# Adaptive-norm shift and scale columns: half of the weight reduction moved from the Vector engine to the PE, with five staging buffers

A Trainium2 kernel in raw Bass, reviewed for correctness before it was run.

## The reference

~~~python
import jax, jax.numpy as jnp
from jax import lax
import numpy as np
D_MODEL = 1024
BATCH = 1
SEQ = 512
DEPTH = 1
CHUNK = 64
CONV_W = D_MODEL
CONV_A_K = 3
LRU_W = D_MODEL
LRU_HEADS = 8
LRU_BW = LRU_W // LRU_HEADS
CONV_B_K = 4
LRU_C = 8.0
D_FF = 4 * D_MODEL
N_MOD = 6
N_IN = 3 * CONV_W + 2 * LRU_W + 2 * D_MODEL
EPS = 1e-6
SPLITS = (CONV_W, 2 * CONV_W, 3 * CONV_W, 3 * CONV_W + LRU_W,
          3 * CONV_W + 2 * LRU_W, 3 * CONV_W + 2 * LRU_W + D_MODEL)
kernel_name = "hybrid_shortconv_rglru_sandwich_adaln"
def rms_norm(x, g):
    xf = x.astype(jnp.float32)
    y = xf * lax.rsqrt(jnp.mean(xf * xf, axis=-1, keepdims=True) + EPS)
    return (y * g.astype(jnp.float32)).astype(x.dtype)
def causal_dwconv(x, w, b):
    k_w = w.shape[0]
    s = x.shape[1]
    xp = jnp.pad(x, ((0, 0), (k_w - 1, 0), (0, 0)))
    y = b
    for k in range(k_w):
        y = y + xp[:, k:k + s, :] * w[k]
    return y
def block_diag_linear(x, w, b):
    bsz, s, _ = x.shape
    xh = x.reshape(bsz, s, LRU_HEADS, LRU_BW)
    y = jnp.einsum("bshi,hij->bshj", xh, w).reshape(bsz, s, LRU_W)
    return y + b
def _lin_combine(left, right):
    a1, b1 = left
    a2, b2 = right
    return a1 * a2, a2 * b1 + b2
def chunked_linear_scan(a, b):
    bsz, s, w = a.shape
    n = s // CHUNK
    a_c = a.reshape(bsz, n, CHUNK, w)
    b_c = b.reshape(bsz, n, CHUNK, w)
    a_cum, h_loc = lax.associative_scan(_lin_combine, (a_c, b_c), axis=2)
    def step(h_prev, inp):
        a_k, h_k = inp
        h_full = h_k + a_k * h_prev[:, None, :]
        return h_full[:, -1, :], h_full
    h0 = jnp.zeros((bsz, w), a.dtype)
    _, hs = lax.scan(step, h0, (jnp.swapaxes(a_cum, 0, 1), jnp.swapaxes(h_loc, 0, 1)))
    return jnp.swapaxes(hs, 0, 1).reshape(bsz, s, w)
def rg_lru(x, w_r, b_r, w_i, b_i, lam):
    xf = x.astype(jnp.float32)
    r = jax.nn.sigmoid(block_diag_linear(xf, w_r.astype(jnp.float32), b_r.astype(jnp.float32)))
    i = jax.nn.sigmoid(block_diag_linear(xf, w_i.astype(jnp.float32), b_i.astype(jnp.float32)))
    log_a = -LRU_C * r * jax.nn.softplus(-lam.astype(jnp.float32))
    a = jnp.exp(log_a)
    mult = jnp.sqrt(-jnp.expm1(2.0 * log_a))
    h = chunked_linear_scan(a, mult * (i * xf))
    return h.astype(x.dtype)
def hybrid_mixer(h, w_in, conv_a_w, conv_a_b, w_a_out, conv_b_w, conv_b_b,
                 w_gate_r, b_gate_r, w_gate_i, b_gate_i, lru_lambda, w_b_out, w_o):
    proj = h @ w_in
    b_a, c_a, v_a, x_b, g_b, u_a, u_b = jnp.split(proj, SPLITS, axis=-1)
    y_a = b_a * causal_dwconv(c_a * v_a, conv_a_w, conv_a_b)
    x_b = causal_dwconv(x_b, conv_b_w, conv_b_b)
    y_b = rg_lru(x_b, w_gate_r, b_gate_r, w_gate_i, b_gate_i, lru_lambda) * jax.nn.gelu(g_b)
    m = jax.nn.sigmoid(u_a) * (y_a @ w_a_out) + jax.nn.sigmoid(u_b) * (y_b @ w_b_out)
    return m @ w_o
def sq_relu_mlp(h, w_up, w_down):
    return jnp.square(jax.nn.relu(h @ w_up)) @ w_down
def setup_inputs(seed: int = 0) -> dict:
    key = jax.random.key(seed)
    ks = jax.random.split(key, 24)
    L, D = DEPTH, D_MODEL
    f32 = jnp.float32
    def nrm(k, shape, scale):
        return jax.random.normal(k, shape, f32) * scale
    u = jax.random.uniform(ks[15], (L, LRU_W), f32, 0.9, 0.999)
    return {
        "x": nrm(ks[0], (BATCH, SEQ, D), 1.0),
        "c": nrm(ks[1], (BATCH, D), 1.0),
        "w_mod": nrm(ks[2], (L, D, N_MOD * D), 0.5 * D ** -0.5),
        "b_mod": nrm(ks[3], (L, N_MOD * D), 0.02),
        "g_pre_mix": 1.0 + nrm(ks[4], (L, D), 0.02),
        "g_post_mix": 1.0 + nrm(ks[5], (L, D), 0.02),
        "w_in": nrm(ks[6], (L, D, N_IN), D ** -0.5),
        "conv_a_w": nrm(ks[7], (L, CONV_A_K, CONV_W), CONV_A_K ** -0.5),
        "conv_a_b": nrm(ks[8], (L, CONV_W), 0.02),
        "w_a_out": nrm(ks[9], (L, CONV_W, D), CONV_W ** -0.5),
        "conv_b_w": nrm(ks[10], (L, CONV_B_K, LRU_W), CONV_B_K ** -0.5),
        "conv_b_b": nrm(ks[11], (L, LRU_W), 0.02),
        "w_gate_r": nrm(ks[12], (L, LRU_HEADS, LRU_BW, LRU_BW), LRU_BW ** -0.5),
        "b_gate_r": nrm(ks[13], (L, LRU_W), 0.02),
        "w_gate_i": nrm(ks[14], (L, LRU_HEADS, LRU_BW, LRU_BW), LRU_BW ** -0.5),
        "b_gate_i": nrm(ks[16], (L, LRU_W), 0.02),
        "lru_lambda": jnp.log(u) - jnp.log1p(-u),
        "w_b_out": nrm(ks[17], (L, LRU_W, D), LRU_W ** -0.5),
        "w_o": nrm(ks[18], (L, D, D), D ** -0.5),
        "g_pre_mlp": 1.0 + nrm(ks[19], (L, D), 0.02),
        "g_post_mlp": 1.0 + nrm(ks[20], (L, D), 0.02),
        "w_mlp_up": nrm(ks[21], (L, D, D_FF), D ** -0.5),
        "w_mlp_down": nrm(ks[22], (L, D_FF, D), D_FF ** -0.5),
    }
def reference(x, c, w_mod, b_mod, g_pre_mix, g_post_mix, w_in, conv_a_w, conv_a_b,
              w_a_out, conv_b_w, conv_b_b, w_gate_r, b_gate_r, w_gate_i, b_gate_i,
              lru_lambda, w_b_out, w_o, g_pre_mlp, g_post_mlp, w_mlp_up, w_mlp_down):
    c_act = jax.nn.silu(c)
    for l in range(DEPTH):
        mod = (c_act @ w_mod[l] + b_mod[l])[:, None, :]
        sh_m, sc_m, gt_m, sh_f, sc_f, gt_f = jnp.split(mod, N_MOD, axis=-1)
        h = rms_norm(x, g_pre_mix[l]) * (1.0 + sc_m) + sh_m
        y = hybrid_mixer(h, w_in[l], conv_a_w[l], conv_a_b[l], w_a_out[l],
                         conv_b_w[l], conv_b_b[l], w_gate_r[l], b_gate_r[l],
                         w_gate_i[l], b_gate_i[l], lru_lambda[l], w_b_out[l], w_o[l])
        x = x + gt_m * rms_norm(y, g_post_mix[l])
        h = rms_norm(x, g_pre_mlp[l]) * (1.0 + sc_f) + sh_f
        y = sq_relu_mlp(h, w_mlp_up[l], w_mlp_down[l])
        x = x + gt_f * rms_norm(y, g_post_mlp[l])
    return x
_drawn_inputs = setup_inputs
def setup_inputs(seed=0):
    import zlib
    import numpy as np
    out = dict(_drawn_inputs(seed))
    spreads = {}
    factors = {'g_pre_mix': 5.911,
     'g_post_mix': 8.0,
     'conv_a_b': 64.0,
     'conv_b_b': 64.0,
     'b_gate_r': 200.0,
     'b_gate_i': 200.0,
     'g_pre_mlp': 28.139,
     'g_post_mlp': 104.964}
    for name, (base, spread) in spreads.items():
        noise = np.random.default_rng([zlib.crc32(name.encode()), seed]).standard_normal(out[name].shape)
        drawn = base * np.exp(spread * noise) if base else spread * noise
        out[name] = __import__('jax').numpy.asarray(drawn.astype(out[name].dtype))
    for name, factor in factors.items():
        out[name] = (out[name] * factor).astype(out[name].dtype)
    return out
~~~

## The kernel before

This version passed the check below.

Parts that the change does not touch are left out, as marked.

~~~python
import concourse.bass as bass
from concourse import mybir
from contextlib import ExitStack
def hybrid_layer_kernel(nc, x, c, w_mod, b_mod, g_pre_mix, g_post_mix, w_in, conv_a_w, conv_a_b,
                        w_a_out, conv_b_w, conv_b_b, w_gate_r, b_gate_r, w_gate_i, b_gate_i,
                        lru_lambda, w_b_out, w_o, g_pre_mlp, g_post_mlp, w_mlp_up, w_mlp_down, out):
    f32 = mybir.dt.float32
    f32r = mybir.dt.float32r
    ALU = mybir.AluOpType
    ACT = mybir.ActivationFunctionType
    AX = mybir.AxisListType
    ds = bass.ds
    P = 128
    SEQ, D = x.shape[1], x.shape[2]
    NB = D // P
    TB = SEQ // P
    FB = w_mlp_up.shape[2] // P
    HALF = D // 2
    KA, KB = conv_a_w.shape[1], conv_b_w.shape[1]
    EPS = 1e-6
    LRU_C = 8.0
    RING = 4
    U_GATE, U_BOUT, U_WO, U_UP = 4 * NB, 8 * NB, 9 * NB, 10 * NB
    U_DOWN = U_UP + FB
# ... lines 25 to 33 left out
    COL_B, COL_C, COL_V, COL_XB, COL_G, COL_UA, COL_UB = [j * D for j in range(7)]
    ctx = ExitStack()
    with ctx:
        def sem(name):
            return ctx.enter_context(nc.semaphore(name))
        def sb(name, shape, dt=f32):
            return ctx.enter_context(nc.sbuf_tensor(name, shape, dt))
# ... lines 41 to 54 left out
        KIB = 1024
        ROW = SEQ * 4
# ... lines 57 to 60 left out
        arena = ctx.enter_context(nc.sbuf_tensor("arena", [P, arena_bytes // 4], f32))
        O_XS, O_HT, O_YA, O_YB, O_RING, O_RAW, O_HM, O_MB, O_MR, O_GS = [
            base + KIB * k for k in (0, 16, 48, 80, 112, 144, 160, 176, 192, 200)]
        def at(name, shape, off, dt=f32):
            return nc.alloc_sbuf_tensor_at(name, shape, dt, offset=off)
        xs = at("xs", [P, TB, D], O_XS)
# ... lines 67 to 79 left out
        h2_lo = at("h2_lo", [P, NB, SEQ], O_YB + 16 * KIB, f32r)
        w_hi = at("w_hi", [P, RING, D], O_RING, f32r)
        w_lo = at("w_lo", [P, RING, D], O_RING + 16 * KIB, f32r)
        raw = at("raw", [P, RING, D], O_RAW)
        xnt = at("xnt", [P, NB, SEQ], O_HM)
        hm = at("hm", [P, NB, SEQ], O_HM)
        modb = at("modb", [P, 4 * D], O_MB)
        modb_lo = at("modb_lo", [P, 4 * D], O_MB, f32r)
        modb_hi = at("modb_hi", [P, HALF], O_XS + (NB - 1) * ROW, f32r)
        modb_hi_last = at("modb_hi_last", [P, HALF], O_HT, f32r)
        modraw = at("modraw", [P, 2, 2, HALF], O_MR)
        g_bc = at("g_bc", [P, 2, D], O_MR)
        gel = at("gel", [P, SEQ], O_GS)
        sig_a = at("sig_a", [P, SEQ], O_GS + ROW)
        picked = at("picked", [P, HALF // P, P], O_GS)[:, :, :]
        M0_BUFS = 3
        mod0_raw = at("mod0_raw", [P, M0_BUFS, NB // 2, 2, 2 * P], O_YB)
        mod0 = at("mod0", [P, 2, D], O_YB + 24 * KIB)
        vrows = at("vrows", [P, P], O_MB)
        crows = at("crows", [NB, P], O_MB + KIB)
        raw0 = at("raw0", [P, RING, D], O_YA)
        w0_hi = at("w0_hi", [P, RING, D], O_XS, f32r)
        w0_lo = at("w0_lo", [P, RING, D], O_MB, f32r)
        xc, xc_hi, xc_lo, c_sb, ca, r_t, i_t, t_t, a_t, q_t = [
            at(nm, [P, SEQ], O_YB + ROW * k, f32r if nm in ("xc_hi", "xc_lo") else f32)
            for k, nm in enumerate("xc xc_hi xc_lo c_sb ca r_t i_t t_t a_t q_t".split())]
        g_hi = at("g_hi", [P, 2, P], O_YB + 20 * KIB, f32r)
        g_lo = at("g_lo", [P, 2, P], O_YB + 21 * KIB, f32r)
        graw = at("graw", [P, 2, P], O_YB + 22 * KIB)
        xbp = at("xbp", [P, KB - 1 + SEQ], O_YB + 25 * KIB)
        cvp = at("cvp", [P, KA - 1 + SEQ], O_YB + 28 * KIB)
        y1 = at("y1", [P, D], O_HM)
# ... lines 112 to 120 left out
        ps = ctx.enter_context(nc.psum_tensor("ps", [P, 8, HALF], f32))
        B_R, B_I, B_T0, B_T1 = 4, 5, 6, 7
        C_GX, C_GM, C_AW, C_AB, C_BW = 0, NB, 2 * NB, (2 + KA) * NB, (3 + KA) * NB
        C_BB = C_BW + KB * NB
        C_BR, C_BI, C_LAM = C_BB + NB, C_BB + 2 * NB, C_BB + 3 * NB
        C_BS, C_BC = C_LAM + NB, C_LAM + 2 * NB
        NCOL = C_BC + NB
        vectors = [(C_GX, g_pre_mix[0]), (C_GM, g_pre_mlp[0]), (C_AB, conv_a_b[0]),
                   (C_BB, conv_b_b[0]), (C_BR, b_gate_r[0]), (C_BI, b_gate_i[0]), (C_LAM, lru_lambda[0]),
                   (C_BS, b_mod[0, 0:D]), (C_BC, b_mod[0, D:2 * D])]
        vectors = [(off, vec.rearrange("(b p) -> b p", p=P)) for off, vec in vectors]
        vectors += [(C_AW, conv_a_w[0].rearrange("k (b p) -> (k b) p", p=P)),
                    (C_BW, conv_b_w[0].rearrange("k (b p) -> (k b) p", p=P))]
        c_in = sem("c_in")
        vec_in = sem("vec_in")
        vec_pool_in = sem("vec_pool_in")
        xr_in0 = sem("xr_in0")
        xr_in1 = sem("xr_in1")
        xr_in2 = sem("xr_in2")
        xr_in3 = sem("xr_in3")
        mod0_in0 = sem("mod0_in0")
        mod0_in1 = sem("mod0_in1")
        mod0_in2 = sem("mod0_in2")
        raw0a_in = sem("raw0a_in")
        raw0b_in = sem("raw0b_in")
        raw0c_in = sem("raw0c_in")
        raw_in0 = sem("raw_in0")
        raw_in1 = sem("raw_in1")
        raw_in2 = sem("raw_in2")
        raw_in3 = sem("raw_in3")
        graw_in = sem("graw_in")
        modraw_in0 = sem("modraw_in0")
        modraw_in1 = sem("modraw_in1")
        bmod_in = sem("bmod_in")
        gbc_in = sem("gbc_in")
        out_done = sem("out_done")
        loads_begun = sem("loads_begun")
        const_ready = sem("const_ready")
        zeromb_ready = sem("zeromb_ready")
# ... lines 160 to 240 left out
        h2_f32_dve = sem("h2_f32_dve")
        h2_hi_ready = sem("h2_hi_ready")
        h2_lo_ready = sem("h2_lo_ready")
        relu_ready = sem("relu_ready")
        hid_ready = sem("hid_ready")
        hd_hi_ready = sem("hd_hi_ready")
        hd_lo_ready = sem("hd_lo_ready")
        z_done = sem("z_done")
        z_sq = sem("z_sq")
        z_sqrt = sem("z_sqrt")
        z_gained = sem("z_gained")
        z_rstd = sem("z_rstd")
        z_out = sem("z_out")
        raw_in = [raw_in0, raw_in1, raw_in2, raw_in3]
        xr_in = [xr_in0, xr_in1, xr_in2, xr_in3]
        mod0_in = [mod0_in0, mod0_in1, mod0_in2]
        modraw_in = [modraw_in0, modraw_in1]
        SP_STEPS = 16
        WO_ORDER = [0, 1, RING, 2, RING + 1, 3, RING + 2, RING + 3]
        def wo_count(k):
            return split_count(U_WO) + WO_ORDER.index(k)
        def split_count(u):
            return u - RING + 1
        def wait(eng, semaphore, count):
            if not isinstance(count, int) or count > 0:
                eng.wait_ge(semaphore, count)
        def mm3(dst, l_hi, l_lo, r_hi, r_lo, first, last):
            nc.tensor.matmul(dst, l_hi, r_hi, start=first, stop=False)
            nc.tensor.matmul(dst, l_hi, r_lo, start=False, stop=False)
            return nc.tensor.matmul(dst, l_lo, r_hi, start=False, stop=last)
        def load_vectors(eng, some, semaphore):
            for off, rows in some:
                eng.dma_start(vrows[off:off + rows.shape[0], :], rows).then_inc(semaphore, 16)
        block = ctx.enter_context(nc.Block())
        @block.sync
        def _(sp_eng):
            def load_unit(u, slot, src):
                wait(sp_eng, w_lo_ready, split_count(u - RING))
                sp_eng.sem_inc(loads_begun, 1)
                dst = raw[:, slot, :]
                if len(src.shape) == 3:
                    dst = dst.rearrange("p (k n) -> p k n", k=NB)
                sp_eng.dma_start(dst, src).then_inc(raw_in[slot], 16)
            def load_gates(n):
                wait(sp_eng, g_lo_ready, n)
                sp_eng.dma_start(graw[:, 0, :], w_gate_r[0, ds(n, 1)].rearrange("a p j -> p (a j)")).then_inc(graw_in, 16)
                sp_eng.dma_start(graw[:, 1, :], w_gate_i[0, ds(n, 1)].rearrange("a p j -> p (a j)")).then_inc(graw_in, 16)
            def load_mod0(i):
                wait(sp_eng, mod0_acc, NB // 2 * (i - M0_BUFS + 1))
                ks = slice(i % 2 * NB // 2, (i % 2 + 1) * NB // 2)
                for a in range(2):
                    col = a * D + i // 2 * 2 * P
                    sp_eng.dma_start(mod0_raw[:, i % M0_BUFS, :, a, :],
                                     w_mod_v[:, ks, col:col + 2 * P]).then_inc(mod0_in[i % M0_BUFS], 16)
            def load_first_units(ks, semaphore):
                for j, col in enumerate((COL_XB, COL_C, COL_V, COL_B)):
                    sp_eng.dma_start(raw0[:, j, :].rearrange("p (k n) -> p k n", k=NB)[:, ks, :],
                                     w_in_v[:, ks, col:col + P]).then_inc(semaphore, 16)
            load_mod0(0)
            for t in range(TB):
                sp_eng.dma_start(xs[:, t, :], x_v[:, t, :]).then_inc(xr_in[t], 16)
                if t == 0:
                    load_vectors(sp_eng, vectors[1::3], vec_in)
            load_mod0(1)
            load_first_units(slice(0, 2), raw0a_in)
            load_unit(RING, 0, w_in_v[:, :, COL_XB + P:COL_XB + 2 * P])
            load_mod0(2)
            load_mod0(3)
            load_first_units(slice(2, 4), raw0b_in)
            load_mod0(4)
            load_mod0(5)
            load_first_units(slice(4, NB), raw0c_in)
            load_mod0(6)
            load_mod0(7)
            load_unit(RING + 1, 1, w_in_v[:, :, COL_C + P:COL_C + 2 * P])
            load_unit(RING + 2, 2, w_in_v[:, :, COL_V + P:COL_V + 2 * P])
            load_unit(RING + 3, 3, w_in_v[:, :, COL_B + P:COL_B + 2 * P])
            sp_eng.wait_ge(mod0_acc, NB // 2 * NB)
            load_gates(0)
            with sp_eng.Fori(2, NB) as n:
                for j, col in enumerate((COL_XB, COL_C, COL_V, COL_B)):
                    load_unit(4 * n + j, j, w_in_v[:, :, ds(col + n * P, P)])
                    if j == 0:
                        load_gates(n - 1)
            load_gates(NB - 1)
            gate_cols = ((w_in_v, COL_G), (w_in_v, COL_UA), (w_a_v, 0), (w_in_v, COL_UB))
            b_cols = tuple((w_b_v, j * P) for j in range(RING))
            for j, (view, col) in enumerate(gate_cols):
                load_unit(U_GATE + j, j, view[:, :, ds(col, P)])
            def mod_and_next(n, nxt, nxt_cols):
                for j, (view, col) in enumerate(nxt_cols):
                    wait(sp_eng, mod_acc, 8 * n + 2 * j - 2)
                    sp_eng.sem_inc(loads_begun, 1)
                    sp_eng.dma_start(modraw[:, j % 2, :, :],
# ... lines 335 to 340 left out
            for j in range(RING):
                load_unit(U_BOUT + RING + j, j, w_b_v[:, :, (RING + j) * P:(RING + j + 1) * P])
            sp_eng.wait_ge(mod_acc, 8 * NB)
            sp_eng.dma_start(g_bc[:, 0, :], g_post_mix[0:1, :].to_broadcast([P, D])).then_inc(gbc_in, 16)
            sp_eng.dma_start(g_bc[:, 1, :], g_post_mlp[0:1, :].to_broadcast([P, D])).then_inc(gbc_in, 16)
            for k in range(NB):
                if k >= RING:
                    sp_eng.wait_ge(w_lo_ready, wo_count(k - RING))
                load_unit(U_WO + k, k % RING, w_o_v[:, k, :])
            sp_eng.wait_ge(m_f32, NB)
            for t in range(TB):
                sp_eng.dma_start(xs[:, t, :], x_v[:, t, :]).then_inc(xr_in[t], 16)
            with sp_eng.Fori(0, FB // RING) as q:
                for j in range(RING):
# ... lines 355 to 358 left out
            for t in range(TB):
                for h in range(2):
                    sp_eng.wait_ge(z_out, 2 * t + h + 1)
                    sp_eng.dma_start(out_v[:, t, h * HALF:(h + 1) * HALF],
                                     xs[:, t, h * HALF:(h + 1) * HALF]).then_inc(out_done, 16)
            sp_eng.wait_ge(out_done, 16 * 2 * TB)
        @block.gpsimd
        def _(pool):
            nc.gpsimd.memset(ident[:, :], 0.0).then_inc(const_ready, 1)
            pool.wait_ge(const_ready, 1)
            nc.gpsimd.affine_select(out=ident[:, :], in_=ident[:, :], compare_op=ALU.not_equal, fill=1.0,
                                    base=0, pattern=[[-1, P]], channel_multiplier=1).then_inc(const_ready, 1)
            nc.gpsimd.memset(ones[:, :], 1.0).then_inc(const_ready, 1)
            nc.gpsimd.memset(eps_t[:, :], EPS).then_inc(const_ready, 1)
            load_vectors(pool, vectors[0::3], vec_pool_in)
            pool.wait_ge(cols_sum, 1)
            for q in range(NB // 2):
# ... lines 376 to 379 left out
                if q == 0:
                    pool.wait_ge(w_hi_ready, split_count(RING))
                    nc.gpsimd.tensor_tensor(w_lo[:, 0, :], raw[:, 0, :], w_hi[:, 0, :].bitcast(f32),
                                            ALU.subtract).then_inc(w_lo_ready, 1)
            pool.wait_ge(mod0_sum, NB // 2)
            nc.gpsimd.memset(xbp[:, 0:KB - 1], 0.0).then_inc(const_ready, 1)
            nc.gpsimd.memset(cvp[:, 0:KA - 1], 0.0).then_inc(const_ready, 1)
# ... lines 387 to 391 left out
        def _(act):
            A = nc.scalar.activation
            def split_hi(u, slot, u_free=None):
                if u_free is None:
                    u_free = 0 if isinstance(u, int) and u < 2 * RING else u - RING + 1
                wait(act, unit_done, u_free)
                act.wait_ge(raw_in[slot], 16 * (u // RING))
                A(w_hi[:, slot, :], raw[:, slot, :], ACT.Copy).then_inc(w_hi_ready, 1)
            act.dma_start(crows[:, :], c[0].rearrange("(b p) -> b p", p=P)).then_inc(c_in, 16)
            load_vectors(act, vectors[2::3], vec_in)
            act.wait_ge(c_sum, 1)
            A(c_act[:, :], ps[:, B_T0, 0:NB], ACT.Sigmoid).then_inc(sig_c, 1)
            act.wait_ge(const_ready, 4)
            for t in range(TB):
                act.wait_ge(xr_in[t], 16)
                wait(act, x_sq, t)
                A(junk0[:, :], xs[:, t, :], ACT.Square, accum_out=stat[:, t:t + 1]).then_inc(x_sq, 1)
                act.wait_ge(x_sq, t + 1)
# ... lines 410 to 438 left out
            def split_gates(n):
                wait(act, gates_done, n)
                act.wait_ge(graw_in, 32 * (n + 1))
                A(g_hi[:, :, :], graw[:, :, :], ACT.Copy).then_inc(g_hi_ready, 1)
# ... lines 443 to 454 left out
            def mix(n, after_xb, splits, xb_bank=0):
                act.wait_ge(unit_done, 4 * n + 1)
                wait(act, xc_conv, 3 * n)
                A(xbp[:, KB - 1:], ps[:, xb_bank, :], ACT.Copy).then_inc(xb_copied, 1)
                wait(act, ix_ready, n)
                A(xc[:, :], ps[:, xb_bank, :], ACT.Identity, scale=cols[:, ds(C_BW + (KB - 1) * NB + n, 1)],
                  bias=cols[:, ds(C_BB + n, 1)]).then_inc(xc_tap, 1)
# ... lines 462 to 467 left out
                after_xb()
                wait(act, gates_done, n)
                act.wait_ge(xc_conv, 3 * (n + 1))
                A(xc_hi[:, :], xc[:, :], ACT.Copy).then_inc(xc_hi_ready, 1)
                split_gates(n)
                if not first:
                    act.wait_ge(unit_done, 4 * n + 2)
                    wait(act, cv_ready, n)
                    A(c_sb[:, :], ps[:, 1, :], ACT.Copy).then_inc(c_copied, 1)
                if splits[1] is not None:
# ... lines 478 to 502 left out
            def gate(n):
                later = not isinstance(n, int)
                act.wait_ge(unit_done, U_GATE + 4 * n + 1)
                wait(act, yb_lo_ready, n)
                A(gel[:, :], ps[:, 0, :], ACT.Gelu_apprx_tanh).then_inc(gelu_ready, 1)
                if later:
# ... lines 509 to 512 left out
                act.wait_ge(unit_done, U_GATE + 4 * n + 2)
                wait(act, m_part, n)
                A(sig_a[:, :], ps[:, 1, :], ACT.Sigmoid).then_inc(siga_ready, 1)
                split_hi(U_GATE + 4 * n + 5, 1)
# ... lines 517 to 568 left out
            for t in range(TB):
# ... lines 570 to 583 left out
                act.wait_ge(xn2_tr, t + 1)
                wait(act, h2_lo_ready, 2 * t)
                for k in range(NB // 2):
                    A(h2f[:, k, :], ps[:, B_R + 2 * (t % 2), k * P:(k + 1) * P], ACT.Identity,
                      scale=s_mlp[:, k:k + 1], bias=mcol[:, NB + k:NB + k + 1]).then_inc(h2_f32, 1)
                for part, semaphore in enumerate((h2_f32, h2_f32_dve)):
                    act.wait_ge(semaphore, NB // 2 * (t + 1))
                    ks = slice(part * NB // 2, (part + 1) * NB // 2)
                    A(h2_hi[:, ks, t * P:(t + 1) * P], h2f[:, ks, :], ACT.Copy).then_inc(h2_hi_ready, 1)
            def up(n, j):
                act.wait_ge(unit_done, U_UP + n + 1)
                wait(act, hid_ready, n - 1)
                A(relu_t[:, j % 2, :], ps[:, j, :], ACT.Relu).then_inc(relu_ready, 1)
                split_hi(U_UP + n + RING, j)
# ... lines 598 to 628 left out
        def _(dve):
            V = nc.vector
# ... lines 631 to 635 left out
            dve.wait_ge(sig_c, 1)
            V.tensor_tensor(c_act[:, :], c_act[:, :], ps[:, B_T0, 0:NB], ALU.mult).then_inc(cact, 1)
            dve.wait_ge(cact, 1)
            def softplus_step(i):
                if i == 0:
                    dve.wait_ge(sp_act, 1)
# ... lines 642 to 648 left out
                elif i == 3:
                    ins = V.tensor_tensor(sp[:, 3, :], sp[:, 2, :], sp[:, 2, :], ALU.mult)
                elif i == 4:
                    ins = V.tensor_scalar(sp[:, 4, :], sp[:, 3, :], 1.0 / 17, None, ALU.mult)
                elif 5 <= i < 12:
                    ins = V.scalar_tensor_tensor(sp[:, 4, :], sp[:, 4, :], 1.0 / (25 - 2 * i), sp[:, 3, :], ALU.add, ALU.mult)
                elif i == 12:
                    ins = V.scalar_tensor_tensor(sp[:, 4, :], sp[:, 4, :], 1.0, sp[:, 2, :], ALU.add, ALU.mult)
                elif i == 13:
                    ins = V.tensor_scalar(sp[:, 5, :], cols[:, C_LAM:C_LAM + NB], -LRU_C, 0.0, ALU.mult, ALU.max)
                elif i == 14:
                    ins = V.scalar_tensor_tensor(k_pos[:, :], sp[:, 4, :], 2.0 * LRU_C, sp[:, 5, :], ALU.mult, ALU.add)
                elif i == 15:
                    ins = V.tensor_scalar(k_neg[:, :], k_pos[:, :], -1.0, None, ALU.mult)
                ins.then_inc(sp_step, 1)
            def mod0_steps(i, steps=range(NB // 2), softplus_from=None):
                if i >= NB:
                    return
                if steps.start == 0:
                    dve.wait_ge(mod0_in[i % M0_BUFS], 32 * (i // M0_BUFS + 1))
                acc = mod0[:, :, i // 2 * 2 * P:(i // 2 + 1) * 2 * P]
                for m in steps:
                    k = i % 2 * NB // 2 + m
                    part = mod0_raw[:, i % M0_BUFS, m, :, :]
                    if k == 0:
                        V.tensor_scalar(acc, part, c_act[:, 0:1], None, ALU.mult).then_inc(mod0_acc, 1)
                    else:
                        dve.wait_ge(mod0_acc, i // 2 * NB + k)
                        V.scalar_tensor_tensor(acc, part, c_act[:, k:k + 1], acc, ALU.mult, ALU.add).then_inc(mod0_acc, 1)
                    if softplus_from is not None and softplus_from < SP_STEPS:
                        softplus_step(softplus_from + m)
            mod0_steps(0)
            dve.wait_ge(cols_sum, 1)
            V.tensor_copy(cols[:, 0:NCOL], ps[:, B_T1, 0:NCOL]).then_inc(cols_ready, 1)
            dve.wait_ge(cols_ready, 1)
            V.scalar_tensor_tensor(sp[:, 0, :], cols[:, C_LAM:C_LAM + NB], -1.0, cols[:, C_LAM:C_LAM + NB],
                                   ALU.mult, ALU.min).then_inc(sp_step, 1)
            V.tensor_scalar(cols[:, C_BC:C_BC + NB], cols[:, C_BC:C_BC + NB], 1.0, None, ALU.add).then_inc(cols_ready, 1)
            for t in range(TB):
                dve.wait_ge(x_sqrt, t + 1)
                V.reciprocal(stat[:, 8 + t:9 + t], stat[:, 4 + t:5 + t]).then_inc(x_rstd, 1)
                dve.wait_ge(x_rstd, t + 1)
                V.tensor_scalar(xs[:, t, :], xs[:, t, :], stat[:, 8 + t:9 + t], None, ALU.mult).then_inc(x_norm, 1)
            mod0_steps(1)
            dve.wait_ge(x_tr, NB)
            def evacuate(banks):
                for k in banks:
                    V.tensor_copy(xnt[:, k, :], ps[:, k, :]).then_inc(xnt_ready_dve, 1)
            evacuate((3, 6))
            dve.wait_ge(cols_ready, 2)
            for p in range(NB // 2):
                if p > 0:
                    mod0_steps(2 * p + 2, range(0, 2), softplus_from=8 * p)
                dve.wait_ge(mod0_sum, p + 1)
                k = 2 * p
                V.tensor_tensor(mcol[:, k:k + 2], ps[:, B_T1, k:k + 2], cols[:, C_BS + k:C_BS + k + 2], ALU.add).then_inc(col0_ready, 1)
                for k in (2 * p, 2 * p + 1):
                    V.scalar_tensor_tensor(s_mix[:, k:k + 1], ps[:, B_T1, NB + k:NB + k + 1], cols[:, C_BC + k:C_BC + k + 1],
                                           cols[:, C_GX + k:C_GX + k + 1], ALU.add, ALU.mult).then_inc(col0_ready, 1)
                if p == 0:
                    evacuate((4, 5))
                else:
                    mod0_steps(2 * p + 2, range(2, 4), softplus_from=8 * p)
                for k in (2 * p, 2 * p + 1):
                    if k == 1:
                        mod0_steps(2, softplus_from=0)
                    if k % 2 == 1:
                        mod0_steps(2 * p + 3, softplus_from=8 * p + 4)
                    dve.wait_ge(h_hi, k + 1)
                    V.tensor_tensor(ht_lo[:, k, :], xnt[:, k, :], f(ht_hi[:, k, :]), ALU.subtract).then_inc(h_lo, 1)
            dve.wait_ge(w_lo_ready, split_count(RING))
            split_lo(RING + 1, 1)
            dve.wait_ge(sp_step, SP_STEPS + 1)
            def diagonal_product(src, count):
                wait(dve, diag_step, 2 * count)
                V.tensor_tensor(picked, src.rearrange("p (b j) -> p b j", j=P),
                                ident[:, None, :].to_broadcast([P, HALF // P, P]), ALU.mult).then_inc(diag_step, 1)
            def diagonal_sum(dst, count):
                dve.wait_ge(diag_step, 2 * count + 1)
                V.tensor_reduce(dst, picked, AX.X, ALU.add).then_inc(diag_step, 1)
            def recurrence_gates(n):
                dve.wait_ge(i_ready, n + 1)
                V.tensor_tensor(i_t[:, :], i_t[:, :], xc[:, :], ALU.mult).then_inc(ix_ready, 1)
                dve.wait_ge(q_ready, n + 1)
                V.scalar_tensor_tensor(q_t[:, :], q_t[:, :], 1.0, t_t[:, :], ALU.add, ALU.mult).then_inc(q2_ready, 1)
            def recurrence_scan(n):
# ... lines 735 to 739 left out
            def mix(n, after_conv, splits):
# ... lines 741 to 746 left out
                for k in range(KB - 1):
                    wait(dve, xc_conv, 3 * n + k)
                    V.scalar_tensor_tensor(xc[:, :], xbp[:, k:k + SEQ], cols[:, ds(C_BW + k * NB + n, 1)], xc[:, :],
                                           ALU.mult, ALU.add).then_inc(xc_conv, 1)
# ... lines 751 to 753 left out
                dve.wait_ge(xc_hi_ready, n + 1)
                wait(dve, gates_done, n)
                V.tensor_tensor(xc_lo[:, :], xc[:, :], f(xc_hi[:, :]), ALU.subtract).then_inc(xc_lo_ready, 1)
                dve.wait_ge(g_hi_ready, n + 1)
                V.tensor_tensor(g_lo[:, :, :], graw[:, :, :], f(g_hi[:, :, :]), ALU.subtract).then_inc(g_lo_ready, 1)
                if not first:
                    dve.wait_ge(unit_done, 4 * n + 3)
                    dve.wait_ge(c_copied, n + 1)
                    wait(dve, ca_tap, n)
                    V.tensor_tensor(cvp[:, KA - 1:], c_sb[:, :], ps[:, 2, :], ALU.mult).then_inc(cv_ready, 1)
                if splits[1] is not None:
                    split_lo(splits[1], splits[1] % RING if isinstance(n, int) else 1)
                dve.wait_ge(ca_tap, n + 1)
                for k in range(KA - 1):
                    wait(dve, ca_conv, 2 * n + k)
                    V.scalar_tensor_tensor(ca[:, :], cvp[:, k:k + SEQ], cols[:, ds(C_AW + k * NB + n, 1)], ca[:, :],
                                           ALU.mult, ALU.add).then_inc(ca_conv, 1)
# ... lines 771 to 793 left out
            def gate(n, after_g):
                def mod_chunk(j):
                    dve.wait_ge(modraw_in[j % 2], 16 * (2 * n + j // 2 + 1))
                    for a in range(2):
                        wait(dve, mod_acc, 8 * n + 2 * j + a)
                        V.scalar_tensor_tensor(modb[:, ds(n * HALF, HALF)], modraw[:, j % 2, a, :],
                                               c_act[:, 2 * j + a:2 * j + a + 1], modb[:, ds(n * HALF, HALF)],
# ... lines 801 to 856 left out
            for t in range(TB):
# ... lines 858 to 873 left out
                dve.wait_ge(x1_rstd, t + 1)
                wait(dve, xn2_tr, t)
                V.tensor_scalar(xn2[:, :], xs[:, t, :], stat[:, 15:16], None, ALU.mult).then_inc(xn2_ready, 1)
                if t == TB - 2:
                    split_lo(U_UP + 1, 1)
                    split_lo(U_UP + 2, 2)
                dve.wait_ge(xn2_tr, t + 1)
                wait(dve, h2_lo_ready, 2 * t)
                for k in range(NB // 2, NB):
                    V.tensor_scalar(h2f[:, k, :], ps[:, B_I + 2 * (t % 2), (k - NB // 2) * P:(k - NB // 2 + 1) * P],
                                    s_mlp[:, k:k + 1], mcol[:, NB + k:NB + k + 1], ALU.mult, ALU.add).then_inc(h2_f32_dve, 1)
                for part in range(2):
                    dve.wait_ge(h2_hi_ready, 2 * t + part + 1)
                    ks = slice(part * NB // 2, (part + 1) * NB // 2)
                    V.tensor_tensor(h2_lo[:, ks, t * P:(t + 1) * P], h2f[:, ks, :], f(h2_hi[:, ks, t * P:(t + 1) * P]),
# ... lines 889 to 913 left out
            for t in range(TB):
                for h in range(2):
                    cs = slice(h * HALF, (h + 1) * HALF)
                    dve.wait_ge(z_sq, 3 * t + 2 * h + 1)
                    wait(dve, z_out, 2 * t)
                    V.tensor_tensor(y2[:, cs], ps[:, 2 * t + h, :], modb[:, 3 * D + h * HALF:3 * D + (h + 1) * HALF],
                                    ALU.mult).then_inc(z_gained, 1)
# ... lines 921 to 929 left out
        def _(pe):
            def column_unit(u, slot, r_hi, r_lo, bank):
                pe.wait_ge(w_lo_ready, split_count(u))
                for k in range(NB):
                    last = mm3(ps[:, bank, :], w_hi[:, slot, k * P:(k + 1) * P], w_lo[:, slot, k * P:(k + 1) * P],
                               r_hi[:, k, :], r_lo[:, k, :], k == 0, k == NB - 1)
                last.then_inc(unit_done, 1)
            pe.wait_ge(c_in, 16)
            pe.wait_ge(const_ready, 2)
            nc.tensor.transpose(ps[:, B_T0, 0:NB], crows[:, :], ident[0:NB, 0:NB]).then_inc(c_sum, 1)
            pe.wait_ge(vec_in, 16 * (len(vectors[1::3]) + len(vectors[2::3])))
            pe.wait_ge(vec_pool_in, 16 * len(vectors[0::3]))
            nc.tensor.transpose(ps[:, B_T1, 0:NCOL], vrows[0:NCOL, :], ident[0:NCOL, 0:NCOL]).then_inc(cols_sum, 1)
            pe.wait_ge(cact, 1)
            for t in range(TB):
                pe.wait_ge(x_norm, t + 1)
                for k in range(NB):
                    if t == 0 and k == B_T1:
                        pe.wait_ge(cols_ready, 1)
                    last = nc.tensor.transpose(ps[:, k, t * P:(t + 1) * P], xs[:, t, k * P:(k + 1) * P], ident[:, :])
                    if t == TB - 1:
                        last.then_inc(x_tr, 1)
            def mod0_columns(p):
                pe.wait_ge(mod0_acc, NB * (p + 1))
                for j in (2 * p, 2 * p + 1):
                    for a in range(2):
                        last = nc.tensor.matmul(ps[:, B_T1, a * NB + j:a * NB + j + 1], mod0[:, a, j * P:(j + 1) * P],
                                                ones[:, 0:1], start=True, stop=True)
                last.then_inc(mod0_sum, 1)
            pe.wait_ge(xnt_ready, 1)
            pe.wait_ge(const_ready, 3)
            mod0_columns(0)
            pe.wait_ge(xnt_ready, 4)
            pe.wait_ge(xnt_ready_dve, 1)
            for k in range(NB):
                if k % 2 == 0:
                    pe.wait_ge(w0_lo_ready, k // 2 + 1)
                pe.wait_ge(h_lo, k + 1)
                ks = slice(k * P, (k + 1) * P)
                for j in range(RING + 1):
                    if k == 0 and j == RING:
                        pe.wait_ge(xnt_ready_dve, 2)
                        pe.wait_ge(w_lo_ready, split_count(RING))
# ... lines 973 to 976 left out
                    if k == NB - 1:
                        last.then_inc(unit_done, 1)
            def gates(n):
                pe.wait_ge(xc_lo_ready, n + 1)
                pe.wait_ge(g_lo_ready, n + 1)
                wait(pe, r_ready, n)
                mm3(ps[:, B_R, :], g_hi[:, 0, :], g_lo[:, 0, :], xc_hi[:, :], xc_lo[:, :], True, True)
                wait(pe, i_ready, n)
                mm3(ps[:, B_I, :], g_hi[:, 1, :], g_lo[:, 1, :], xc_hi[:, :], xc_lo[:, :], True, True).then_inc(gates_done, 1)
            def mix(n, after_xb, after_c):
                if not isinstance(n, int):
# ... lines 988 to 998 left out
            with pe.Fori(2, NB) as n:
                mix(n, lambda: gates(n - 1), lambda: None)
            def gate(n, bank_sems, before, after_g, after_a):
                u = U_GATE + 4 * n
                pe.wait_ge(bank_sems[0], n + before)
                column_unit(u, 0, ht_hi, ht_lo, 0)
                after_g()
                pe.wait_ge(bank_sems[1], n + before)
                column_unit(u + 1, 1, ht_hi, ht_lo, 1)
                pe.wait_ge(bank_sems[2], n + before)
                pe.wait_ge(ya_lo_ready, NB)
                column_unit(u + 2, 2, ya_hi, ya_lo, 2)
                after_a()
                pe.wait_ge(bank_sems[3], n + before)
                column_unit(u + 3, 3, ht_hi, ht_lo, 3)
            def mod_columns(n, hi):
                pe.wait_ge(mod_lo_ready, n + 1)
                wait(pe, mod_copied, n)
                nc.tensor.matmul(ps[:, B_T0, :], ones[:, :].bitcast(f32r), hi[:, :], start=True, stop=False)
                nc.tensor.matmul(ps[:, B_T0, :], ones[:, :].bitcast(f32r), modb_lo[:, ds(n * HALF, HALF)], start=False, stop=True).then_inc(mod_sum, 1)
            gate(0, (xc_tap, c_copied, cv_ready, ya_f32), NB, lambda: gates(NB - 1), lambda: None)
            with pe.Fori(1, NB) as n:
# ... lines 1021 to 1031 left out
            TR_AFTER = 5
            def transposes(t):
# ... lines 1034 to 1037 left out
                for k in range(NB):
                    last = nc.tensor.transpose(ps[:, B_R + k // 4 + 2 * (t % 2), (k % 4) * P:(k % 4 + 1) * P],
                                               xn2[:, k * P:(k + 1) * P], ident[:, :])
                last.then_inc(xn2_tr, 1)
            for t in range(TB):
                if t < 2:
# ... lines 1044 to 1047 left out
                for k in order:
# ... lines 1049 to 1056 left out
                    if t == TB - 1:
                        last.then_inc(unit_done, 1)
                    if t >= 1 and k == order[TR_AFTER]:
                        transposes(t - 1)
                if t < TB - 1:
                    last.then_inc(y_done, 1)
            def up_first(j, tokens, halfway=lambda: None):
                pe.wait_ge(w_lo_ready, split_count(U_UP + j))
# ... lines 1065 to 1071 left out
                if tokens.start > 0:
                    last.then_inc(unit_done, 1)
            first, second = slice(0, SEQ // 2), slice(SEQ // 2, SEQ)
            up_first(0, first)
# ... lines 1076 to 1081 left out
            with pe.Fori(1, FB // RING) as q:
                for j in range(RING):
                    pe.wait_ge(relu_ready, RING * (q - 1) + j + 1)
                    column_unit(U_UP + RING * q + j, j, h2_hi, h2_lo, j)
            def down(slot, t, first, last, halves=range(2)):
                for h in halves:
                    cs = slice(h * HALF, (h + 1) * HALF)
# ... lines 1089 to 1123 left out
_INS = ['x', 'c', 'w_mod', 'b_mod', 'g_pre_mix', 'g_post_mix', 'w_in', 'conv_a_w', 'conv_a_b',
        'w_a_out', 'conv_b_w', 'conv_b_b', 'w_gate_r', 'b_gate_r', 'w_gate_i', 'b_gate_i',
        'lru_lambda', 'w_b_out', 'w_o', 'g_pre_mlp', 'g_post_mlp', 'w_mlp_up', 'w_mlp_down']
_OUTS = [((1, 512, 1024), 'float32')]
def kernel(**inputs):
# ... lines 1129 to 1134 left out
    for name in _INS:
        a = _np.ascontiguousarray(inputs[name])
        arrays[f"in_{name}_dram"] = a
        args.append(nc.dram_tensor(f"in_{name}_dram", a.shape, _mybir.dt.from_np(a.dtype), kind="ExternalInput").ap())
    for i, (shape, dtype) in enumerate(_OUTS):
        dt = _mybir.dt.from_np(_np.dtype(dtype))
        args.append(nc.dram_tensor(f"out_{i}_dram", shape, dt, kind="ExternalOutput").ap())
# ... lines 1142 to 1145 left out
~~~

## The change

The change shortens the Vector engine's share of `c_act @ w_mod` for the pre-mixer shift and scale columns. The Vector engine now accumulates only the first four row blocks of each column pair into `mod0`. The PE adds the other four by multiplying the raw weight tiles with columns of `c_act` in the same PSUM accumulation group. Staging grows from three to five 8 KiB buffers so that loads run further ahead, and each buffer is released by whichever engine consumed it.

~~~diff
--- before.py
+++ after.py
@@ -91,10 +91,11 @@
         g_bc = at("g_bc", [P, 2, D], O_MR)
         gel = at("gel", [P, SEQ], O_GS)
         sig_a = at("sig_a", [P, SEQ], O_GS + ROW)
         picked = at("picked", [P, HALF // P, P], O_GS)[:, :, :]
-        M0_BUFS = 3
-        mod0_raw = at("mod0_raw", [P, M0_BUFS, NB // 2, 2, 2 * P], O_YB)
+        M0_BUFS = 5
+        mod0_raw = [at(f"mod0_raw{b}", [P, NB // 2, 2, 2 * P], off)
+                    for b, off in enumerate((O_YB, O_YB + 8 * KIB, O_YB + 16 * KIB, O_YA + 16 * KIB, O_YA + 24 * KIB))]
         mod0 = at("mod0", [P, 2, D], O_YB + 24 * KIB)
         vrows = at("vrows", [P, P], O_MB)
         crows = at("crows", [NB, P], O_MB + KIB)
         raw0 = at("raw0", [P, RING, D], O_YA)
@@ -140,8 +141,10 @@
         xr_in3 = sem("xr_in3")
         mod0_in0 = sem("mod0_in0")
         mod0_in1 = sem("mod0_in1")
         mod0_in2 = sem("mod0_in2")
+        mod0_in3 = sem("mod0_in3")
+        mod0_in4 = sem("mod0_in4")
         raw0a_in = sem("raw0a_in")
         raw0b_in = sem("raw0b_in")
         raw0c_in = sem("raw0c_in")
         raw_in0 = sem("raw_in0")
@@ -252,9 +255,9 @@
         z_rstd = sem("z_rstd")
         z_out = sem("z_out")
         raw_in = [raw_in0, raw_in1, raw_in2, raw_in3]
         xr_in = [xr_in0, xr_in1, xr_in2, xr_in3]
-        mod0_in = [mod0_in0, mod0_in1, mod0_in2]
+        mod0_in = [mod0_in0, mod0_in1, mod0_in2, mod0_in3, mod0_in4]
         modraw_in = [modraw_in0, modraw_in1]
         SP_STEPS = 16
         WO_ORDER = [0, 1, RING, 2, RING + 1, 3, RING + 2, RING + 3]
         def wo_count(k):
@@ -285,13 +288,17 @@
                 wait(sp_eng, g_lo_ready, n)
                 sp_eng.dma_start(graw[:, 0, :], w_gate_r[0, ds(n, 1)].rearrange("a p j -> p (a j)")).then_inc(graw_in, 16)
                 sp_eng.dma_start(graw[:, 1, :], w_gate_i[0, ds(n, 1)].rearrange("a p j -> p (a j)")).then_inc(graw_in, 16)
             def load_mod0(i):
-                wait(sp_eng, mod0_acc, NB // 2 * (i - M0_BUFS + 1))
+                before = i - M0_BUFS
+                if before >= 0 and before % 2 == 0:
+                    sp_eng.wait_ge(mod0_acc, NB // 2 * (before // 2 + 1))
+                elif before >= 0:
+                    sp_eng.wait_ge(mod0_sum, before // 2 + 1)
                 ks = slice(i % 2 * NB // 2, (i % 2 + 1) * NB // 2)
                 for a in range(2):
                     col = a * D + i // 2 * 2 * P
-                    sp_eng.dma_start(mod0_raw[:, i % M0_BUFS, :, a, :],
+                    sp_eng.dma_start(mod0_raw[i % M0_BUFS][:, :, a, :],
                                      w_mod_v[:, ks, col:col + 2 * P]).then_inc(mod0_in[i % M0_BUFS], 16)
             def load_first_units(ks, semaphore):
                 for j, col in enumerate((COL_XB, COL_C, COL_V, COL_B)):
                     sp_eng.dma_start(raw0[:, j, :].rearrange("p (k n) -> p k n", k=NB)[:, ks, :],
@@ -314,9 +321,9 @@
             load_mod0(7)
             load_unit(RING + 1, 1, w_in_v[:, :, COL_C + P:COL_C + 2 * P])
             load_unit(RING + 2, 2, w_in_v[:, :, COL_V + P:COL_V + 2 * P])
             load_unit(RING + 3, 3, w_in_v[:, :, COL_B + P:COL_B + 2 * P])
-            sp_eng.wait_ge(mod0_acc, NB // 2 * NB)
+            sp_eng.wait_ge(mod0_acc, NB // 2 * (NB // 2))
             load_gates(0)
             with sp_eng.Fori(2, NB) as n:
                 for j, col in enumerate((COL_XB, COL_C, COL_V, COL_B)):
                     load_unit(4 * n + j, j, w_in_v[:, :, ds(col + n * P, P)])
@@ -660,24 +667,24 @@
                     ins = V.scalar_tensor_tensor(k_pos[:, :], sp[:, 4, :], 2.0 * LRU_C, sp[:, 5, :], ALU.mult, ALU.add)
                 elif i == 15:
                     ins = V.tensor_scalar(k_neg[:, :], k_pos[:, :], -1.0, None, ALU.mult)
                 ins.then_inc(sp_step, 1)
-            def mod0_steps(i, steps=range(NB // 2), softplus_from=None):
-                if i >= NB:
+            def mod0_steps(p, steps=range(NB // 2), softplus_from=None):
+                if p >= NB // 2:
                     return
+                i = 2 * p
                 if steps.start == 0:
                     dve.wait_ge(mod0_in[i % M0_BUFS], 32 * (i // M0_BUFS + 1))
-                acc = mod0[:, :, i // 2 * 2 * P:(i // 2 + 1) * 2 * P]
-                for m in steps:
-                    k = i % 2 * NB // 2 + m
-                    part = mod0_raw[:, i % M0_BUFS, m, :, :]
+                acc = mod0[:, :, p * 2 * P:(p + 1) * 2 * P]
+                for k in steps:
+                    part = mod0_raw[i % M0_BUFS][:, k, :, :]
                     if k == 0:
                         V.tensor_scalar(acc, part, c_act[:, 0:1], None, ALU.mult).then_inc(mod0_acc, 1)
                     else:
-                        dve.wait_ge(mod0_acc, i // 2 * NB + k)
+                        dve.wait_ge(mod0_acc, p * (NB // 2) + k)
                         V.scalar_tensor_tensor(acc, part, c_act[:, k:k + 1], acc, ALU.mult, ALU.add).then_inc(mod0_acc, 1)
                     if softplus_from is not None and softplus_from < SP_STEPS:
-                        softplus_step(softplus_from + m)
+                        softplus_step(softplus_from + k)
             mod0_steps(0)
             dve.wait_ge(cols_sum, 1)
             V.tensor_copy(cols[:, 0:NCOL], ps[:, B_T1, 0:NCOL]).then_inc(cols_ready, 1)
             dve.wait_ge(cols_ready, 1)
@@ -688,18 +695,17 @@
                 dve.wait_ge(x_sqrt, t + 1)
                 V.reciprocal(stat[:, 8 + t:9 + t], stat[:, 4 + t:5 + t]).then_inc(x_rstd, 1)
                 dve.wait_ge(x_rstd, t + 1)
                 V.tensor_scalar(xs[:, t, :], xs[:, t, :], stat[:, 8 + t:9 + t], None, ALU.mult).then_inc(x_norm, 1)
-            mod0_steps(1)
             dve.wait_ge(x_tr, NB)
             def evacuate(banks):
                 for k in banks:
                     V.tensor_copy(xnt[:, k, :], ps[:, k, :]).then_inc(xnt_ready_dve, 1)
             evacuate((3, 6))
             dve.wait_ge(cols_ready, 2)
             for p in range(NB // 2):
                 if p > 0:
-                    mod0_steps(2 * p + 2, range(0, 2), softplus_from=8 * p)
+                    mod0_steps(p + 1, range(0, 2), softplus_from=8 * p)
                 dve.wait_ge(mod0_sum, p + 1)
                 k = 2 * p
                 V.tensor_tensor(mcol[:, k:k + 2], ps[:, B_T1, k:k + 2], cols[:, C_BS + k:C_BS + k + 2], ALU.add).then_inc(col0_ready, 1)
                 for k in (2 * p, 2 * p + 1):
@@ -707,16 +713,17 @@
                                            cols[:, C_GX + k:C_GX + k + 1], ALU.add, ALU.mult).then_inc(col0_ready, 1)
                 if p == 0:
                     evacuate((4, 5))
                 else:
-                    mod0_steps(2 * p + 2, range(2, 4), softplus_from=8 * p)
+                    mod0_steps(p + 1, range(2, 4), softplus_from=8 * p)
                 for k in (2 * p, 2 * p + 1):
                     if k == 1:
-                        mod0_steps(2, softplus_from=0)
-                    if k % 2 == 1:
-                        mod0_steps(2 * p + 3, softplus_from=8 * p + 4)
+                        mod0_steps(1, softplus_from=0)
                     dve.wait_ge(h_hi, k + 1)
                     V.tensor_tensor(ht_lo[:, k, :], xnt[:, k, :], f(ht_hi[:, k, :]), ALU.subtract).then_inc(h_lo, 1)
+                    if k % 2 == 1 and 8 * p + 4 < SP_STEPS:
+                        for m in range(NB // 2):
+                            softplus_step(8 * p + 4 + m)
             dve.wait_ge(w_lo_ready, split_count(RING))
             split_lo(RING + 1, 1)
             dve.wait_ge(sp_step, SP_STEPS + 1)
             def diagonal_product(src, count):
@@ -949,13 +956,18 @@
                     last = nc.tensor.transpose(ps[:, k, t * P:(t + 1) * P], xs[:, t, k * P:(k + 1) * P], ident[:, :])
                     if t == TB - 1:
                         last.then_inc(x_tr, 1)
             def mod0_columns(p):
-                pe.wait_ge(mod0_acc, NB * (p + 1))
+                i = 2 * p + 1
+                pe.wait_ge(mod0_in[i % M0_BUFS], 32 * (i // M0_BUFS + 1))
+                pe.wait_ge(mod0_acc, NB // 2 * (p + 1))
                 for j in (2 * p, 2 * p + 1):
                     for a in range(2):
-                        last = nc.tensor.matmul(ps[:, B_T1, a * NB + j:a * NB + j + 1], mod0[:, a, j * P:(j + 1) * P],
-                                                ones[:, 0:1], start=True, stop=True)
+                        dst = ps[:, B_T1, a * NB + j:a * NB + j + 1]
+                        nc.tensor.matmul(dst, mod0[:, a, j * P:(j + 1) * P], ones[:, 0:1], start=True, stop=False)
+                        for m in range(NB // 2):
+                            last = nc.tensor.matmul(dst, mod0_raw[i % M0_BUFS][:, m, a, (j - 2 * p) * P:(j - 2 * p + 1) * P],
+                                                    c_act[:, NB // 2 + m:NB // 2 + m + 1], start=False, stop=m == NB // 2 - 1)
                 last.then_inc(mod0_sum, 1)
             pe.wait_ge(xnt_ready, 1)
             pe.wait_ge(const_ready, 3)
             mod0_columns(0)
~~~

## The check

The check is the build for the chip, then a run in the instruction-level simulator with its race detector on. The run must end, and the outputs must be finite and agree with the reference within bounds. The ways it can end:

A. it passes
B. a data race: two accesses to the same memory (SBUF, PSUM or DRAM) that nothing orders, a PSUM bank conflict among them
C. a semaphore race: a wait that different increments can meet, or an increment or clear that is not ordered with a wait and can change what the wait sees
D. deadlock or hang: instructions wait on each other for ever, whether the build finds the cycle, the simulator stops, or the run times out
E. NaN or inf turns up in an output or on the way
F. wrong values: finite, but they differ from the reference by more than the check allows
G. a read of memory that was never written or still holds another tile's data, or an access out of bounds
H. the build refuses the kernel: no space, an operand or instruction that the hardware rules do not allow, or a check of the builder such as low-precision accumulation
I. the chip stops the program with an error

## The review, before the run

**Staging buffers.** Each buffer is 4·2·256·4 B = 8 KiB. Buffers 0 to 2 cover O_YB to O_YB+24 KiB, up to `mod0` at +24. Buffers 3 and 4 cover O_YA+16 to +32 KiB, above the 16 KiB `raw0`. Load i goes to buffer i % 5. Even loads are read by DVE, odd loads by PE.

**Reuse inside the ring is ordered.**
- Load 5 overwrites load 0 after `mod0_acc` ≥ 4, when DVE has finished pair 0.
- Load 6 overwrites load 1 after `mod0_sum` ≥ 1, when PE has finished pair 0.
- Load 7 overwrites load 2 after `mod0_acc` ≥ 8, when DVE has finished pair 1.

**Load semaphores.** Each load adds 32. DVE waits for 32, 32, 32 and 64 on buffers 0, 2, 4 and 1. PE waits for 32, 32, 64 and 64 on buffers 1, 3, 0 and 2. All match `32 * (i // M0_BUFS + 1)`.

**Deadlock.** Each new SP wait is met earlier in DVE or PE program order than the old one. Loads 0 to 4 need no wait. Load 5 needs only `mod0_steps(0)`, load 6 needs `mod0_columns(0)`, and load 7 needs the pair-1 steps. No cycle found.

**Softplus steps.** Steps 0–3 run in `mod0_steps(1)`, 4–7 after k=1, 8–11 in the two halves of `mod0_steps(2)`, and 12–15 after k=3. With the initial increment, `SP_STEPS + 1` is reached.

**PSUM bank B_T1.** Each column's group has one start matmul and four accumulating ones, and groups run one after another, so no group loses its written bits. `mod0_columns(p+1)` needs `mod0_acc` ≥ 4(p+2). That count is reached only by DVE steps placed after DVE's reads of pair p, including the `range(2, 4)` half. No bank conflict found.

**Numerics and operands.** All operands are fp32, `c_act` is covered by the earlier `pe.wait_ge(cact, 1)`, and column `NB // 2 + m` matches the odd load's `ks`. The sum is the same up to rounding order.

**Release of the staging region to the mixer's buffers.** This place deserves the least trust. `graw` sits at O_YB+22 KiB and is 1 KiB long, inside buffer 2 (+16 to +24 KiB). The last load, i=7, goes to 7 % 5 = 2. The 22–23 KiB range is exactly `mod0_raw[2][:, 3, 0, :]`, which `mod0_columns(3)` reads at m=3, a=0, for j=6 and j=7.

SP guards the gate load with `sp_eng.wait_ge(mod0_acc, NB // 2 * (NB // 2))`, a count of 16. Formerly the count of 32 proved that every staging buffer had been read, because DVE was the only reader. Now 16 proves only that DVE's half is finished. PE's reader of buffer 2 itself starts with `pe.wait_ge(mod0_acc, NB // 2 * (p + 1))`, also 16 for p=3. The same increment therefore releases both the reader and the overwriting DMA.

Nothing else separates them. `load_gates(0)` calls `wait(sp_eng, g_lo_ready, 0)`, which emits nothing. The three `load_unit` calls before it have split counts of -2, -1 and 0, so they emit no wait either. SP never waits for `mod0_sum` ≥ 4, nor for load 7's own completion. The gate DMA is thus also unordered against load 7's write of the same bytes; the Trainium skill's DMA page says issuing on the same queue does not order two DMAs' writes. `graw_in` goes to ACT and does not order PE's read.

If the DMA wins, shift columns 6 and 7 are built from gate weights. Even with lucky timing, the accesses remain unordered for a race detector. A wait on `mod0_sum` ≥ NB // 2 before `load_gates(0)` would close it.

**Other overlaps in O_YB.** The pool's memsets of `xbp` and `cvp` wait for `mod0_sum` ≥ 4. ACT's `xc` waits for `unit_done`, which should follow the PE's last columns. The use of O_YA+16 KiB by hidden scratch could not be checked; a clash there would also be a race.

Chances: A 4%, B 90%, C 1%, D 1%, E 0.5%, F 2%, G 0.5%, H 0.5%, I 0.5%.

Forecast: B

## The result

The version failed with a data race.

~~~text
RaceCondition: Single-core race (core 0)
WRITE(graw_101) without proper synchronization with prior op WRITE(mod0_raw2_80) that updates mod0_in2 to 48, but this WRITE only waited on mod0_in2 >= 32. Both are SDMA packets (numbered per (queue, engine) ring, over the whole run, in the order their producers registered them): prior is packets on HWDGE queue of SP (qSPDynamicHW) engines 0,1,2,3,4,5,6,7,8,9,10,11,12,13,14,15 (#35 on engine 0); current is packets on HWDGE queue of SP (qSPDynamicHW) engines 0,1,2,3,4,5,6,7,8,9,10,11,12,13,14,15 (#40 on engine 0): same ring (engine 0), but no packet from #35 up to (not including) #40 carries DM [cut]
Prior Instruction I-156 :  SP DMACopy wait:S[mod0_acc]>=8 out=[dt.float32@mod0_raw2_80_set:[[2048, 128], [512, 4], [1, 256]]] in=[dt.float32@in_w_mod_dram_set+3146496:[[6144, 128], [786432, 4], [1, 256]]] queue=qSPDynamicHW mode=Copy oob_is_err=True cce_op=AluOpType.bypass single_packet=False ant_dge_precooked=True  update:S[mod0_in2]+=16
Current Instruction I-165 :  SP DMACopy wait:S[mod0_acc]>=16 out=[dt.float32@graw_101_set:[[256, 128], [1, 128]]] in=[dt.float32@in_w_gate_r_dram_set:[[128, 128], [1, 128]]] queue=qSPDynamicHW mode=Copy oob_is_err=True cce_op=AluOpType.bypass single_packet=False ant_dge_precooked=True  update:S[graw_in]+=16
~~~

## The repair

A later version passed the same check. Against the failing version:

~~~diff
--- before.py
+++ after.py
@@ -316,19 +316,19 @@
             load_first_units(slice(2, 4), raw0b_in)
             load_mod0(4)
             load_mod0(5)
             load_first_units(slice(4, NB), raw0c_in)
             load_mod0(6)
             load_mod0(7)
             load_unit(RING + 1, 1, w_in_v[:, :, COL_C + P:COL_C + 2 * P])
             load_unit(RING + 2, 2, w_in_v[:, :, COL_V + P:COL_V + 2 * P])
             load_unit(RING + 3, 3, w_in_v[:, :, COL_B + P:COL_B + 2 * P])
-            sp_eng.wait_ge(mod0_acc, NB // 2 * (NB // 2))
+            sp_eng.wait_ge(mod0_sum, NB // 2)
             load_gates(0)
             with sp_eng.Fori(2, NB) as n:
                 for j, col in enumerate((COL_XB, COL_C, COL_V, COL_B)):
                     load_unit(4 * n + j, j, w_in_v[:, :, ds(col + n * P, P)])
                     if j == 0:
                         load_gates(n - 1)
             load_gates(NB - 1)
             gate_cols = ((w_in_v, COL_G), (w_in_v, COL_UA), (w_a_v, 0), (w_in_v, COL_UB))
             b_cols = tuple((w_b_v, j * P) for j in range(RING))
~~~

## Why

**The fault.** The change split the reading of the staging buffers between two engines but kept a release that counts only one of them. Before it, DVE read all eight loads. `sp_eng.wait_ge(mod0_acc, NB // 2 * NB)` (32) therefore proved that each load had landed and been consumed. Afterwards DVE takes the even loads and PE the odd ones. The rewritten wait, `sp_eng.wait_ge(mod0_acc, NB // 2 * (NB // 2))` (16), covers the even loads and, through DVE's own wait for `mod0_sum` ≥ 3 before its last two steps, loads 1, 3 and 5. It does not cover load 7.

**The overlap.** Load 7 goes to buffer 7 % 5 = 2, at `O_YB + 16 * KIB`, 8 KiB long. In it, `[:, 3, 0, :]` starts 3 · 2 KiB = 6 KiB in, so it covers O_YB+22 to +23 KiB. That is exactly `graw`.

**The prior instruction.**
- Its source offset is 3146496 = 512 · 6144 + 768. That is row 512 (the odd half) and column 768 = 3 · 256 with a = 0, so it is the first DMA of `load_mod0(7)`.
- Its `wait:S[mod0_acc]>=8` is the wait load 7 should have, since `before` is 2.
- Load 2 brought `mod0_in2` to 32, and this DMA brings it to 48.
- It is packet #35. The a = 1 DMA and three `load_unit` DMAs follow, which makes #40 the first gate DMA.

**Why the tool says 32.** SP never waits on `mod0_in2` itself. Its wait for `mod0_acc` ≥ 16 inherits what DVE waited for. DVE touches `mod0_in2` only in `mod0_steps(1)`, where i = 2 and the count is 32. The wait for 64 is on PE, in `mod0_columns(3)`: `pe.wait_ge(mod0_in[i % M0_BUFS], 32 * (i // M0_BUFS + 1))`. Nothing SP had waited for depended on it. That the checker's 32 comes by this chain is read from the code; the message does not print it.

Nothing in between adds order. `load_gates(0)` waits for a count of 0, which emits nothing. The three `load_unit` calls have split counts of -2, -1 and 0 and emit nothing either. Being on the same ring does not order the two writes.

**A second unordered pair.** PE's matmuls read the same bytes in `mod0_columns(3)`, which starts at `mod0_acc` ≥ 16, the count that also releases the gate DMA. The code leaves that read unordered against the overwrite. The message reports only the two writes.

**The repair.** It changes one line, to `sp_eng.wait_ge(mod0_sum, NB // 2)`. `mod0_sum` reaches 4 when the last matmul of `mod0_columns(3)` completes.
- PE waited for `mod0_in2` ≥ 64 before that matmul, so both DMAs of load 7 have landed.
- PE's own reads of the buffer are finished.
- PE also waited for `mod0_acc` ≥ 16, so the old condition is still implied.

This cures the fault: it orders the reuse after both the write and the last reader. A wait on `mod0_in2` ≥ 64 alone would answer the printed pair and leave PE's read open (not run). The repaired version keeps the five buffers, their addresses, the load waits and the split accumulation, and it passed, so the check found no fault in those.

**Not settled.** No run shows which access would come first in practice, or whether any value changed. Not every line of PE's loop around `mod0_columns(3)` is shown.

## On a chip

Yes, it could do harm. The Trainium skill's page "DMA: Bandwidth & Descriptors" says two DMAs on the same engine and queue are not ordered in their writes, so a late packet of load 7 could overwrite gate weights; by the code, an early gate DMA could also replace weights PE has yet to read. Nothing shown says how often either would happen.

## The review in hindsight

The forecast was right, and so was the place. Two steps decided it: the byte arithmetic that put `graw` on `mod0_raw2[:, 3, 0, :]`, and the remark that "16 proves only that DVE's half is finished", which holds for load 7, although the count also implies loads 1, 3 and 5 through DVE's wait for `mod0_sum` ≥ 3. The review also named the pair the tool printed, the gate DMA "unordered against load 7's write of the same bytes", and proposed the wait that the repair uses.

A matter of emphasis and a small flaw. It led with PE's read and put the write-write pair second, although the latter is the pair the checker reported. The clause "shift columns 6 and 7 are built from gate weights" says too much: only the m=3 slice is overwritten, one of the eight row blocks summed into those columns.

The doubt about O_YA+16 KiB is answered, as far as the check shows, by the later run, which kept that placement and passed.

## What to carry to other kernels

When part of a buffer's reading moves to another engine, revisit every wait that released that buffer, including the one that hands its bytes to a differently named tensor at the same address. Ask of each release whether its count is raised after the last reader and after the last load has landed; a progress count from one engine does not by itself cover a load that another engine waited for, though it does where the first engine has itself waited, directly or through others, for something that other engine signalled after that wait. A DMA that overwrites an earlier DMA's destination needs that DMA's completion behind it, as here through a reader that waited for it, because sharing a queue does not order the writes.
